# A change to a kernel

A Trainium2 kernel in raw Bass for eight cores. Each change is traced through the code before it is run; then its result is given, and at the end why.

## The inputs

From the reference program:

~~~python
D_MODEL = 2048
BATCH = 1
SEQ = 512
DEPTH = 1
CONV_CH = D_MODEL // 2
ATTN_WIDTH = D_MODEL - CONV_CH
HEAD_DIM = 128
N_HEADS = ATTN_WIDTH // HEAD_DIM
CONV_GROUPS = CONV_CH // HEAD_DIM
CONV_WIDTH = 31
DILATED_PATTERNS = ((128, 1), (512, 4), (2048, 16))
FFN_DIM = 5632
FFN_CONV_WIDTH = 3
IN_COLS = 2 * CONV_CH + 3 * ATTN_WIDTH
RMS_EPS = 1e-6
LN_EPS = 1e-5
NEG_BIG = -1e30
kernel_name = "hybrid_conformer_dilated_attn_encoder"
_drawn_inputs = setup_inputs
def setup_inputs(seed: int = 0) -> dict:
    key = jax.random.key(seed)
    ks = jax.random.split(key, 16)
    f32 = jnp.float32
    nrm = lambda k, shape, scale: jax.random.normal(k, shape, f32) * scale
    return {
        "x": nrm(ks[0], (BATCH, SEQ, D_MODEL), 1.0),
        "norm1_g": 1.0 + nrm(ks[1], (D_MODEL,), 0.02),
        "w_in": nrm(ks[2], (D_MODEL, IN_COLS), D_MODEL ** -0.5),
        "conv_dw_w": nrm(ks[3], (CONV_WIDTH, CONV_CH), CONV_WIDTH ** -0.5),
        "conv_dw_b": nrm(ks[4], (CONV_CH,), 0.01),
        "conv_ln_g": 1.0 + nrm(ks[5], (CONV_CH,), 0.02),
        "conv_ln_b": nrm(ks[6], (CONV_CH,), 0.01),
        "q_norm_g": 1.0 + nrm(ks[7], (HEAD_DIM,), 0.02),
        "k_norm_g": 1.0 + nrm(ks[8], (HEAD_DIM,), 0.02),
        "w_out": nrm(ks[9], (D_MODEL, D_MODEL), D_MODEL ** -0.5),
        "norm2_g": 1.0 + nrm(ks[10], (D_MODEL,), 0.02),
        "w_up": nrm(ks[11], (D_MODEL, 2 * FFN_DIM), D_MODEL ** -0.5),
        "ffn_dw_w": nrm(ks[12], (FFN_CONV_WIDTH, 2 * FFN_DIM), FFN_CONV_WIDTH ** -0.5),
        "ffn_dw_b": nrm(ks[13], (2 * FFN_DIM,), 0.01),
        "w_down": nrm(ks[14], (FFN_DIM, D_MODEL), FFN_DIM ** -0.5),
    }
def setup_inputs(seed=0):
    import zlib
    import numpy as np
    out = dict(_drawn_inputs(seed))
    spreads = {}
    factors = {'norm1_g': 4.828,
     'conv_dw_b': 21.359,
     'conv_ln_g': 16.969,
     'conv_ln_b': 33.968,
     'q_norm_g': 8.0,
     'k_norm_g': 8.0,
     'norm2_g': 4.09,
     'ffn_dw_b': 8.0}
    for name, (base, spread) in spreads.items():
        noise = np.random.default_rng([zlib.crc32(name.encode()), seed]).standard_normal(out[name].shape)
        drawn = base * np.exp(spread * noise) if base else spread * noise
        out[name] = __import__('jax').numpy.asarray(drawn.astype(out[name].dtype))
    for name, factor in factors.items():
        out[name] = (out[name] * factor).astype(out[name].dtype)
    return out
~~~

## The kernel

This version passes the check below. Parts that the changes do not touch are left out, as marked.

~~~python
from contextlib import ExitStack
import numpy as np
import concourse.bass as bass
from concourse import mybir
ALU = mybir.AluOpType
ACT = mybir.ActivationFunctionType
AXIS = mybir.AxisListType
F32 = mybir.dt.float32
F32R = mybir.dt.float32r
FLOAT_MAX = 3.0e38
CORES = 8
P = 128
S = 512
D = 2048
DT = D // P
ROWS = S // CORES
TAPS = 31
HALO = TAPS // 2 + 1
QROWS = ROWS + 2
GROWS = ROWS + 2 * HALO
Q0 = HALO - 1
KEYS = S // P
C = D // 2
CT = C // P
HEADS = 8
HB = 4
F = 5632
FT = F // P
KC = 4
NCOL = 512
HALF = KC // 2 * NCOL
GROUPS = F // NCOL
OUT_COLS = D // NCOL
RMS_EPS, LN_EPS = 1e-6, 1e-5
PATTERNS = ((128, 1), (512, 4), (2048, 16))
C_OUT = DT // KC * 5 * C // NCOL
C_FFN = C_OUT + DT // KC * OUT_COLS
LATE_DOWN = 3
def with_down(g):
    return 0 < g <= GROUPS - LATE_DOWN
def gate_chunk(g):
    return C_FFN if g == 0 else value_end(g - 1) + with_down(g - 1)
def value_end(g):
    return gate_chunk(g) + (2 * DT // KC + OUT_COLS - 1 if with_down(g) else 2 * DT // KC)
def down_end(g):
    if with_down(g + 1):
        return value_end(g + 1) + 1
    return value_end(GROUPS - 1) + OUT_COLS * (g - GROUPS + LATE_DOWN + 1)
CHUNKS = down_end(GROUPS - 1)
UNITS = 2 * CHUNKS
LEAD = 4
SPLITS = 5
WARM_UP = 7
FIRST = 8
BASE_SLOTS = 4
TOKEN_SLOTS = 6
P_G1 = 0
P_G2 = P_G1 + DT
P_CW = P_G2 + DT
P_CB = P_CW + CT * TAPS
P_LG = P_CB + CT
P_LB = P_LG + CT
P_QG = P_LB + CT
P_KG = P_QG + 1
P_FW = P_KG + 1
P_FB = P_FW + 2 * FT * 3
P_ALL = P_FB + 2 * FT
K_ID = 0
K_DIST = K_ID + P
K_LOGN = K_DIST + S
K_MEAN = K_LOGN + S
K_GMASK = K_MEAN + 1
K_QMASK = K_GMASK + 1
K_SUM = K_QMASK + 1
K_ALL = K_SUM + QROWS
SLOPES = [-2.0 ** (-8.0 * (h + 1) / HEADS) for h in range(HEADS)]
# ... lines 77 to 93 left out
        for kg in range(4):
            plan.append(("up_value", g, kg, GROUPS + g))
            if with_down(g):
                plan.append(("down", g - 1, g - 1, kg))
    for g in range(GROUPS - LATE_DOWN, GROUPS):
        plan += [("down", g, g, n) for n in range(OUT_COLS)]
    assert len(plan) == CHUNKS
    return plan
S_TOKENS = BASE_SLOTS
S_KEY_ROWS, S_KEY_HIGH, S_KEY_LOW, S_CONV, S_V_HIGH, S_V_LOW, S_MIX = range(
    S_TOKENS + TOKEN_SLOTS, S_TOKENS + TOKEN_SLOTS + 7)
SLOTS = S_MIX + 1
SLOT_ORDER = [0, 1, 2, 4, 5, S_V_HIGH, S_V_LOW, S_CONV, 3, S_KEY_ROWS, 6, 7, 8, 9, S_KEY_HIGH, S_KEY_LOW]
LATER_ORDER = SLOT_ORDER + [S_MIX]
RESIDUAL_AFTER = C_OUT + len(SLOT_ORDER)
def slot_plan():
    used, last, plan = [0] * SLOTS, {}, []
    for c in range(CHUNKS):
        if c < C_OUT:
            slot = c % BASE_SLOTS
        elif c < C_OUT + len(SLOT_ORDER):
            slot = SLOT_ORDER[c - C_OUT]
        else:
            slot = LATER_ORDER[(c - C_OUT - len(SLOT_ORDER)) % len(LATER_ORDER)]
        used[slot] += 1
        plan.append((slot, used[slot], last.get(slot)))
        last[slot] = c
    return plan
def hybrid_encoder_layer(nc, x_t, x_rows, w_in, w_out, w_up, w_down, params, consts, out):
    plan, slots = chunk_plan(), slot_plan()
    with ExitStack() as ctx:
        def sem(name):
            return ctx.enter_context(nc.semaphore(name))
        start = -(-nc.sbuf_base // 32) * 32
        def place(name, shape, dt, offset):
            size = 4 * int(np.prod(shape[1:]))
            assert offset % 32 == 0 and start + offset + size <= nc.sbuf_usable_end, (
                name, start + offset + size - nc.sbuf_usable_end)
            return nc.alloc_sbuf_tensor_at(name, shape, dt, offset=start + offset), -(-(offset + size) // 32) * 32
# ... lines 133 to 152 left out
        def place_slot(slot, offset):
            raw_slots[slot], end = place(f"w_raw{slot}", [P, KC * NCOL], F32, offset)
            return end
# ... lines 156 to 161 left out
        x_raw, _ = place("x_raw", [P, DT, S], F32, o)
# ... lines 163 to 168 left out
        x_sq, _ = place("x_squares", [P, DT, S], F32, r)
# ... lines 170 to 172 left out
        k_sq, _ = place("k_squares", [P, KEYS, NCOL], F32, r)
# ... lines 174 to 188 left out
        assert e <= o
        place_slot(S_V_HIGH, r)
        place_slot(S_V_LOW, r + slot_bytes)
        up_rows, e = place("up_rows", [P, 2, NCOL], F32, ffn_first)
        down_rows, _ = place("down_rows", [P, 2, NCOL], F32, ffn_first)
        up_conv, e = place("up_conv", [P, 2, KC * ROWS], F32, e)
        gate_act, e = place("gate_act", [P, KC * ROWS], F32, e)
        gated, e = place("gated", [P, KC * ROWS], F32, e)
        assert e <= ffn_first + slot_bytes
        hid, e = place("hidden_parts", [P, 2, KC, 2 * ROWS], F32R, ffn_second)
        up_mid, e = place("up_middle_tap", [P, 2, KC * ROWS], F32, e)
        square_out, e = place("square_out", [P, NCOL], F32, e)
        assert e <= ffn_second + slot_bytes
        last = place_slot(S_CONV, o)
        glu_t, o = place("glu_t", [P, CT, GROWS], F32, o)
        q_sq, _ = place("q_squares", [P, C], F32, o)
        conv_rows, o = place("conv_rows", [P, C], F32, o)
        conv, o = place("conv", [P, CT, QROWS], F32, o)
        assert last <= o
        q_rows, _ = place("q_rows", [P, C], F32, o)
        last = place_slot(S_MIX, o)
        mix_high, o = place("mix_high", [P, DT, QROWS], F32R, o)
        tap_prod, e = place("tap_products", [P, 2, KC, QROWS], F32, o)
        prod_sum, e = place("tap_product_sum", [P, KC, QROWS], F32, e + 4 * HB * QROWS)
        mix_low, o = place("mix_low", [P, DT, QROWS], F32R, o)
        assert e <= o and last <= o
        res, last = place("residual_rows", [P, D], F32, o)
        q_high, o = place("q_high", [P, HEADS, QROWS], F32R, o)
        q_low, o = place("q_low", [P, HEADS, QROWS], F32R, o)
        bias, o = place("bias", [P, S], F32, o)
        probs, o = place("probs", [P, 2, S], F32, o)
        assert last <= o
        acc = ctx.enter_context(nc.psum_tensor("acc", [P, 4, S], F32))
        turn = ctx.enter_context(nc.psum_tensor("turn", [P, 2, S], F32))
        side = ctx.enter_context(nc.psum_tensor("side", [P, 2, S], F32))
        score, attn_o = side[:, 0, :], side[:, 1, :]
        ident = con[:, K_ID:K_ID + P]
        def param(c):
            return par[:, c:c + 1]
        def raw(c):
            return raw_slots[slots[c][0]]
        def tokens(j):
            return x_first[:, j, :] if j < FIRST else x_raw[:, j, :]
        def v_tile(b, hh, blk):
            if b:
                return (t[:, hh, P * blk:P * (blk + 1)] for t in (late_high, late_low))
            return (t[:, blk, P * hh:P * (hh + 1)] for t in (v_high, v_low))
        def v_rows(b, part, blk):
            if b:
                return (late_high, late_low)[part][:, :, P * blk:P * (blk + 1)]
            return (v_high, v_low)[part][:, blk, :].rearrange("p (h n) -> p h n", n=P)
        def by_head(rows):
            return rows.rearrange("p (h n) -> p h n", n=P)
        def tiles(bank, width):
            return bank[:, 0:KC * width].rearrange("p (t n) -> p t n", n=width)
        def flat_tiles(t):
            return t.rearrange("p (t n) -> p t n", n=ROWS)
# ... lines 246 to 261 left out
        conv_turned, conv_rows_ready, centred, ln_squared, ln_ready, ln_turned, swish_done = (sem(n) for n in (
            "conv_turned", "conv_rows_ready", "centred", "ln_squared", "ln_ready", "ln_turned", "swish_done"))
        conv_high_ready, conv_low_ready = sem("conv_high_ready"), sem("conv_low_ready")
        q_rows_ready, q_squared, q_scaled, q_turned, q_high_ready, q_low_ready = (sem(n) for n in (
            "q_rows_ready", "q_squared", "q_scaled", "q_turned", "q_high_ready", "q_low_ready"))
# ... lines 267 to 269 left out
        bias_ready, score_made, max_ready, exp_done, sum_inverted, probs_ready = (sem(n) for n in (
            "bias_ready", "score_made", "max_ready", "exp_done", "sum_inverted", "probs_ready"))
        probs_turned, probs_high_ready, probs_low_ready = (sem(n) for n in (
            "probs_turned", "probs_high_ready", "probs_low_ready"))
        pv_done, heads_high_ready, heads_low_ready = sem("pv_done"), sem("heads_high_ready"), sem("heads_low_ready")
# ... lines 275 to 281 left out
        def arrivals(c):
            return 16 * slots[c][1]
        def splits_for(u):
            return u + 1 + min(u + 1, KC // 2)
        def unit_after(stage, i):
            return 2 * max(c for c in range(CHUNKS) if plan[c][0:2] == (stage, i)) + 2
        X_SPLIT = (None, None, None, None, 3, 3, 8, 9)
        X_SQUARE = {2: (0, 1), 8: (2,), 9: (3,)}
        SQUARED = (0, 1, 4, 5, 6, 2, 7, 3)
        X_ADD, X_STATS = {8: (1, 4), 9: (5, 6), 12: (2,), 14: (7, 3)}, 16
        ADDED = sum(X_ADD.values(), ())
        K_OUT = 17
        GLU_END = [unit_after("gate", j) for j in range(2)]
        GLU_TURN = [u + 1 for u in GLU_END]
        CONV = {30: 2, 31: 3, 36: 4, 37: 3, 46: 3, 47: 3,
                50: 4, 51: 2, 58: 1, 59: 3, 64: 2, 65: 1, 70: 1}
        Q_END = [unit_after("q", j) for j in range(2)]
        Q_NORM = [Q_END[0], Q_END[1] + 1]
        Q_TURN = [Q_END[0] + 2, Q_END[1] + 3]
        K_SQUARE, K_PREP, K_SCALE, K_TURN = (24, 72), (25, 72), (29, 73), ((31, 36), (74, 75))
        SCORE = [[64, 65, 66, 70], [75, 76, 77, 78]]
        PROBS = [[66, 68, 70, 72], [77, 78, 79, 82]]
        PV = [[73, 73, 74, 74], [81, 82, 84, 87]]
        LN_TURN, LN_BACK = (71, 72), 74
        X2_ADD = [2 * (C_OUT + 3 * OUT_COLS + n + 1) for n in range(OUT_COLS)]
        X2_TURN = [u + 2 for u in X2_ADD]
        UP_END = [(2 * gate_chunk(g) + 8, 2 * value_end(g)) for g in range(GROUPS)]
        UP_TURN = [(gate + 2, value + 2) for gate, value in UP_END]
        UP_TAPS = [[[turned + t // (part + 1) for t in range(KC)] for part, turned in enumerate(UP_TURN[g])]
                   for g in range(GROUPS)]
        UP_LAST_TAP = [[taps[-1] + 1 for taps in UP_TAPS[g]] for g in range(GROUPS)]
        GATE_ACT = [last[0] + 3 for last in UP_LAST_TAP]
        GATED = [last[1] for last in UP_LAST_TAP]
        HID_HIGH = [max(gated + 3, 2 * down_end(g - 2) if g >= 2 else 0) for g, gated in enumerate(GATED)]
        HID_LOW = [high + 1 for high in HID_HIGH]
        DOWN_END = [2 * (down_end(GROUPS - 2) + n + 1) for n in range(OUT_COLS - 1)]
        def token_scale(blk):
            return root[:, N_X, blk:blk + 1]
        block = ctx.enter_context(nc.Block())
        @block.sync
        def _(sp):
            def fetch(c):
# ... lines 324 to 340 left out
                if c == 0:
                    for half, arrived in enumerate((first_in, w_arrived[slot])):
                        cols = slice(HALF * half, HALF * (half + 1))
                        fetch_x(half)
                        sp.dma_start(raw(c)[:, cols], w[kg, n][:, cols]).then_inc(arrived, 16)
                elif c == CHUNKS - 1:
                    sp.dma_start(raw(c)[:, 0:HALF], w[kg, n][:, 0:HALF]).then_inc(last_in, 16)
# ... lines 348 to 350 left out
            def fetch_x(pair):
                at = slice(2 * pair, 2 * pair + 2)
                rows = x_first[:, at, :] if at.stop <= FIRST else x_raw[:, at, :]
                sp.dma_start(rows, x_t[:, at, :]).then_inc(x_in[pair], 16)
            sp.dma_start(par[:, 0:P_G2], params[:, 0:P_G2]).then_inc(gain_in, 16)
            fetch(0)
# ... lines 357 to 374 left out
        def _(act):
            count = {"prod": 0}
            def activate(*args, **kwargs):
                return nc.scalar.activation(*args, **kwargs)
            def split_high(u):
                if u >= UNITS:
                    return
                c, half = u // 2, u % 2
                if u == UNITS - 2:
                    act.wait_ge(last_in, 16)
                elif half == 0 or c == CHUNKS - 1:
                    act.wait_ge(w_arrived[slots[c][0]], arrivals(c))
                if u >= SPLITS:
                    act.wait_ge(unit_done, u - SPLITS + 1)
                activate(w_high[:, u % SPLITS, :], raw(c)[:, HALF * half:HALF * (half + 1)], ACT.Copy
                         ).then_inc(w_high_ready, 1)
            def x_high(pair):
                at = slice(2 * pair, 2 * pair + 2)
                act.wait_ge(x_in[pair], 16)
                for j in (2 * pair, 2 * pair + 1):
                    activate(h_high[:, j, :], tokens(j), ACT.Copy, scale=param(P_G1 + j)).then_inc(h_high_ready, 1)
                if 2 * pair >= FIRST:
                    activate(x_sq[:, at, :], x_raw[:, at, :], ACT.Square).then_inc(x_squared, 1)
            def x_square_first(pair):
                at = slice(2 * pair, 2 * pair + 2)
                activate(x_sq[:, at, :], x_first[:, at, :], ACT.Square).then_inc(x_squared, 1)
            def take_root(n, rows, width):
                act.wait_ge(mean_ready[n], 1)
                activate(std[0:rows, n, 0:width], mean_sq[0:rows, n, 0:width], ACT.Sqrt).then_inc(std_ready[n], 1)
            def head(b, hh):
                e = HB * b + hh
                p = probs[0:QROWS, e % 2, :]
                act.wait_ge(max_ready, e + 1)
                activate(p, p, ACT.Exp, bias=neg_max[0:QROWS, e % 2:e % 2 + 1], scale=-1.0,
                         accum_out=row_sum[0:QROWS, e % 2:e % 2 + 1]).then_inc(exp_done, 1)
                act.wait_ge(sum_inverted, e + 1)
                activate(p, p, ACT.Copy, scale=row_inv[0:QROWS, e % 2:e % 2 + 1]).then_inc(probs_ready, 1)
            def conv_products(amount):
                for _ in range(amount):
# ... lines 414 to 426 left out
            def attention(b, u):
                if u == K_SQUARE[b]:
                    act.wait_ge(k_rows_ready, KEYS * (b + 1))
                    if b:
                        act.wait_ge(score_made, HB)
                    activate(k_sq[:], k_rows[:], ACT.Square).then_inc(k_squared, 1)
                if u == K_PREP[b]:
                    take_root((N_K0, N_K1)[b], P, KEYS * HB)
                for hh in range(HB):
                    if u == K_TURN[b][hh // 2]:
                        act.wait_ge(k_turned, HB * b + hh + 1)
                        activate(k_high[:, hh, :], turn[:, hh % 2, :], ACT.Copy, scale=qk_gain[:, 0:1]
                                 ).then_inc(k_high_ready, 1)
                for hh in range(HB):
                    if u == PROBS[b][hh]:
                        act.wait_ge(probs_turned, HB * b + hh + 1)
                        if b and hh == 0:
                            act.wait_ge(pv_done, 1)
                        activate(probs_t_high[:, hh, :], turn[:, hh % 2, 0:KEYS * QROWS], ACT.Copy
                                 ).then_inc(probs_high_ready, 1)
                for hh in range(HB):
                    if u == SCORE[b][hh]:
                        head(b, hh)
                if u == PV[b][-1]:
                    act.wait_ge(pv_done, b + 1)
                    activate(mix_high[:, CT + HB * b:CT + HB * (b + 1), :], tiles(attn_o, QROWS), ACT.Copy
                             ).then_inc(heads_high_ready, 1)
            def up_out(g, part, u):
                act.wait_ge(unit_done, u)
                act.wait_ge(up_scale_ready, 1)
                if g:
                    act.wait_ge(up_turned, 2 * g - 1 + part)
                activate(up_rows[0:QROWS, part, :], side[0:QROWS, part, :], ACT.Copy,
                         scale=up_scale[0:QROWS, :]).then_inc(up_ready, 1)
            def up_first_taps(g, part, t):
                f, tile, at = FT * part + KC * g + t, slice(ROWS * t, ROWS * (t + 1)), QROWS * t
                if t == 0:
                    act.wait_ge(up_turned, 2 * g + part + 1)
                    if g:
                        act.wait_ge(hidden_ready, g)
                activate(up_conv[:, part, tile], turn[:, part, at:at + ROWS], ACT.Identity,
                         scale=param(P_FW + 3 * f), bias=param(P_FB + f))
                activate(up_mid[:, part, tile], turn[:, part, at + 1:at + 1 + ROWS], ACT.Copy,
                         scale=param(P_FW + 3 * f + 1)).then_inc(up_first, 1)
            def down_out(n):
                act.wait_ge(unit_done, 2 * (down_end(GROUPS - 2) + n + 1))
                if n >= 2:
                    act.wait_ge(down_summed, n - 1)
                activate(down_rows[:, n % 2, :], acc[:, n, :], ACT.Copy).then_inc(down_ready, 1)
            act.wait_ge(zeros_ready, 1)
            activate(std[:, 0, 0:1], bias[:, 0:1], ACT.Copy).then_inc(tables_ready, 1)
            act.wait_ge(gain_in, 16)
            for j in range(KC):
# ... lines 480 to 485 left out
                cols = slice(NCOL * (j % 2), NCOL * (j % 2 + 1))
                activate(w_high[:, j // 2, cols], raw(0)[:, NCOL * j:NCOL * (j + 1)], ACT.Copy).then_inc(w_high_ready, 1)
            x_high(2)
            x_high(3)
            for u in range(2, LEAD):
                split_high(u)
            for u in range(UNITS):
# ... lines 493 to 507 left out
                for j in range(2):
                    if u == GLU_END[j]:
                        act.wait_ge(unit_done, u)
                        if j:
                            act.wait_ge(glu_ready, j)
                        activate(gate_sig[0:GROWS, :], side[0:GROWS, 1, :], ACT.Sigmoid,
                                 scale=root[0:GROWS, N_X, 0:1]).then_inc(sig_ready, 1)
                    if u == GLU_TURN[j]:
                        act.wait_ge(glu_turned, j + 1)
                        activate(glu_t[:, KC * j:KC * (j + 1), :], tiles(turn[:, j, :], GROWS), ACT.Copy
                                 ).then_inc(glu_t_ready, 1)
                    if u == Q_END[j]:
                        act.wait_ge(unit_done, u)
                        activate(q_rows[0:QROWS, NCOL * j:NCOL * (j + 1)], side[0:QROWS, j, :], ACT.Copy,
                                 scale=root[0:QROWS, N_X, KEYS:KEYS + 1]).then_inc(q_rows_ready, 1)
                        act.wait_ge(q_rows_ready, j + 1)
                        activate(q_sq[0:QROWS, NCOL * j:NCOL * (j + 1)], q_rows[0:QROWS, NCOL * j:NCOL * (j + 1)],
                                 ACT.Square).then_inc(q_squared, 1)
                    if u == Q_NORM[j]:
                        take_root((N_Q0, N_Q1)[j], QROWS, HB)
                    if u == Q_TURN[j]:
                        act.wait_ge(q_turned, j + 1)
                        activate(q_high[:, HB * j:HB * (j + 1), :], tiles(turn[:, j, :], QROWS), ACT.Copy
                                 ).then_inc(q_high_ready, 1)
                for m in range(2):
                    if u == LN_TURN[m]:
                        act.wait_ge(conv_turned, m + 1)
                        activate(conv_rows[0:QROWS, NCOL * m:NCOL * (m + 1)], attn_o[0:QROWS, :], ACT.Copy,
                                 accum_out=ln_sum[0:QROWS, m:m + 1]).then_inc(conv_rows_ready, 1)
                for b in range(2):
                    attention(b, u)
                if u in CONV:
                    conv_products(CONV[u])
                for m in range(2):
                    half = slice(NCOL * m, NCOL * (m + 1))
                    if u == LN_TURN[1] + 1:
                        act.wait_ge(centred, 1)
                        if m:
                            act.wait_ge(ln_squared, m)
                        activate(conv[0:QROWS].rearrange("p t n -> p (t n)")[:, 0:NCOL], conv_rows[0:QROWS, half],
                                 ACT.Square, accum_out=ln_sq[0:QROWS, m:m + 1]).then_inc(ln_squared, 1)
                    if u == LN_BACK:
                        act.wait_ge(ln_turned, m + 1)
                        for t in range(KC):
                            activate(conv[:, KC * m + t, :], tiles((attn_o, score)[m], QROWS)[:, t, :], ACT.Silu,
                                     scale=param(P_LG + KC * m + t), bias=param(P_LB + KC * m + t)
                                     ).then_inc(swish_done, 1)
                        act.wait_ge(swish_done, KC * (m + 1))
                        activate(mix_high[:, KC * m:KC * (m + 1), :], conv[:, KC * m:KC * (m + 1), :], ACT.Copy
                                 ).then_inc(conv_high_ready, 1)
                if u == LN_TURN[1] + 1:
# ... lines 559 to 594 left out
                for g in range(GROUPS):
# ... lines 596 to 604 left out
                    if u == HID_HIGH[g]:
                        act.wait_ge(hidden_ready, g + 1)
                        if g >= 2:
                            act.wait_ge(unit_done, 2 * down_end(g - 2))
                        activate(hid[:, g % 2, :, 0:ROWS], flat_tiles(gated[:]), ACT.Copy).then_inc(hid_high_ready, 1)
            down_out(OUT_COLS - 1)
        @block.vector
        def _(dve):
            v = nc.vector
            count = {"newton": 0, "small": 0, "conv": 0}
            def newton_inc(ins):
                ins.then_inc(newton_step, 1)
                count["newton"] += 1
                return count["newton"]
            def small_inc(ins):
                ins.then_inc(small_step, 1)
                count["small"] += 1
                return count["small"]
            def split_low(u):
                if u >= UNITS:
                    return
                half = u % 2
                dve.wait_ge(w_high_ready, splits_for(u))
                v.tensor_tensor(w_low[:, u % SPLITS, :], raw(u // 2)[:, HALF * half:HALF * (half + 1)],
                                w_high[:, u % SPLITS, :].bitcast(F32), ALU.subtract).then_inc(w_low_ready, 1)
            def add_squares(pair):
                n = ADDED.index(pair)
                dve.wait_ge(x_squared, max(SQUARED.index(pair), SQUARED.index(0)) + 1)
                if n:
                    dve.wait_ge(x_added, n)
                v.tensor_tensor(x_sq[:, 0:2, :], x_sq[:, 0:2, :], x_sq[:, 2 * pair:2 * pair + 2, :], ALU.add
                                ).then_inc(x_added, 1)
            def x_low(j):
                dve.wait_ge(h_high_ready, j + 1)
                if j >= FIRST:
                    dve.wait_ge(x_squared, SQUARED.index(j // 2) + 1)
                v.scalar_tensor_tensor(out=h_low[:, j, :], in0=tokens(j), scalar=param(P_G1 + j),
                                       in1=h_high[:, j, :].bitcast(F32), op0=ALU.mult, op1=ALU.subtract
                                       ).then_inc(h_low_ready, 1)
            def finish_root(n, rows, width):
                r, step, mean = root[0:rows, n, 0:width], newton[0:rows, 0:width], mean_sq[0:rows, n, 0:width]
                dve.wait_ge(std_ready[n], 1)
                at = newton_inc(v.reciprocal(r, std[0:rows, n, 0:width]))
                dve.wait_ge(newton_step, at)
                at = newton_inc(v.tensor_tensor(step, r, r, ALU.mult))
                dve.wait_ge(newton_step, at)
                at = newton_inc(v.tensor_tensor(step, step, mean, ALU.mult))
                dve.wait_ge(newton_step, at)
                at = newton_inc(v.tensor_scalar(step, step, -0.5, 1.5, ALU.mult, ALU.add))
                dve.wait_ge(newton_step, at)
                v.tensor_tensor(r, r, step, ALU.mult).then_inc(root_ready[n], 1)
                dve.wait_ge(root_ready[n], 1)
            def mean_from(n, src, rows, width, scale, eps):
                v.tensor_scalar(mean_sq[0:rows, n, 0:width], src, scale, eps, ALU.mult, ALU.add).then_inc(mean_ready[n], 1)
            def head_means(n, squares, rows, width):
                at = small_inc(v.tensor_reduce(sums[0:rows, 0:width], squares, AXIS.X, ALU.add))
                dve.wait_ge(small_step, at)
                mean_from(n, sums[0:rows, 0:width], rows, width, 1.0 / P, RMS_EPS)
            def conv_taps(amount):
                for _ in range(amount):
# ... lines 665 to 690 left out
                    else:
                        dve.wait_ge(prod_used, made)
                        dve.wait_ge(tap_done, KC * (n + 1))
                        v.tensor_tensor(conv[:, half, :], conv[:, half, :], prod_sum[:], ALU.add).then_inc(conv_done, 1)
            def head_bias(e):
                v.scalar_tensor_tensor(out=bias[0:QROWS, :], in0=con[0:QROWS, K_DIST:K_DIST + S], scalar=SLOPES[e],
                                       in1=con[0:QROWS, K_LOGN:K_LOGN + S], op0=ALU.mult, op1=ALU.add
                                       ).then_inc(bias_ready, 1)
            def head(b, hh):
# ... lines 700 to 706 left out
                v.tensor_tensor_reduce(p, score[0:QROWS, :], bias[0:QROWS, :], -1.0, FLOAT_MAX, ALU.add, ALU.min,
                                       neg_max[0:QROWS, e % 2:e % 2 + 1]).then_inc(max_ready, 1)
                if e + 1 < HEADS:
                    dve.wait_ge(max_ready, e + 1)
                    head_bias(e + 1)
                dve.wait_ge(exp_done, e + 1)
                v.reciprocal(row_inv[0:QROWS, e % 2:e % 2 + 1], row_sum[0:QROWS, e % 2:e % 2 + 1]
                             ).then_inc(sum_inverted, 1)
            def attention(b, u):
                if u == K_PREP[b]:
                    dve.wait_ge(k_squared, b + 1)
                    head_means((N_K0, N_K1)[b], k_sq[:].rearrange("p b (h n) -> p (b h) n", n=P), P, KEYS * HB)
                if u == K_SCALE[b]:
                    n = (N_K0, N_K1)[b]
                    finish_root(n, P, KEYS * HB)
                    rows = k_rows[:].rearrange("p b (h n) -> p (b h) n", n=P)
                    v.tensor_tensor(rows, rows, root[:, n, :].unsqueeze(2).broadcast_to([P, KEYS * HB, P]), ALU.mult
                                    ).then_inc(k_scaled, 1)
                for hh in range(HB):
                    if u == K_TURN[b][hh // 2]:
                        dve.wait_ge(k_high_ready, HB * b + hh + 1)
                        v.scalar_tensor_tensor(out=k_low[:, hh, :], in0=turn[:, hh % 2, :], scalar=qk_gain[:, 0:1],
                                               in1=k_high[:, hh, :].bitcast(F32), op0=ALU.mult, op1=ALU.subtract
                                               ).then_inc(k_low_ready, 1)
                for hh in range(HB):
                    if u == PROBS[b][hh]:
                        dve.wait_ge(probs_high_ready, HB * b + hh + 1)
                        v.tensor_tensor(probs_t_low[:, hh, :], turn[:, hh % 2, 0:KEYS * QROWS],
                                        probs_t_high[:, hh, :].bitcast(F32), ALU.subtract).then_inc(probs_low_ready, 1)
                for hh in range(HB):
                    if u == SCORE[b][hh]:
                        head(b, hh)
                if u == PV[b][-1]:
                    dve.wait_ge(heads_high_ready, b + 1)
                    at = slice(CT + HB * b, CT + HB * (b + 1))
                    v.tensor_tensor(mix_low[:, at, :], tiles(attn_o, QROWS), mix_high[:, at, :].bitcast(F32),
                                    ALU.subtract).then_inc(heads_low_ready, 1)
            def up_taps(g, part):
                tap = 2 * g + part
                dve.wait_ge(up_first, KC * (tap + 1))
                for t in range(KC):
                    f = FT * part + KC * g + t
                    y = up_conv[:, part, ROWS * t:ROWS * (t + 1)]
                    v.scalar_tensor_tensor(out=y, in0=turn[:, part, QROWS * t + 2:QROWS * t + 2 + ROWS],
                                           scalar=param(P_FW + 3 * f + 2), in1=y, op0=ALU.mult, op1=ALU.add
                                           ).then_inc(up_tap, 1)
                dve.wait_ge(up_tap, KC * (tap + 1))
                v.tensor_tensor(up_conv[:, part, :], up_conv[:, part, :], up_mid[:, part, :], ALU.add
                                ).then_inc(up_summed, 1)
            v.memset(bias[:], 0.0).then_inc(zeros_ready, 1)
            dve.wait_ge(gain_in, 16)
            for j in range(KC):
# ... lines 759 to 763 left out
                v.tensor_tensor(w_low[:, j // 2, cols], raw(0)[:, NCOL * j:NCOL * (j + 1)],
                                w_high[:, j // 2, cols].bitcast(F32), ALU.subtract).then_inc(w_low_ready, 1)
            for j in range(4, 8):
                x_low(j)
            for u in range(2, LEAD):
                split_low(u)
            for u in range(UNITS):
# ... lines 771 to 794 left out
                for j in range(2):
                    if u == GLU_END[j]:
                        dve.wait_ge(sig_ready, j + 1)
                        if j:
                            dve.wait_ge(glu_turned, j)
                        v.scalar_tensor_tensor(out=glu_rows[0:GROWS, :], in0=side[0:GROWS, 0, :],
                                               scalar=glu_scale[0:GROWS, :], in1=gate_sig[0:GROWS, :],
                                               op0=ALU.mult, op1=ALU.mult).then_inc(glu_ready, 1)
                for j in range(2):
                    at = slice(HB * j, HB * (j + 1))
                    if u == Q_NORM[j]:
                        n, cols = (N_Q0, N_Q1)[j], slice(NCOL * j, NCOL * (j + 1))
                        dve.wait_ge(q_squared, j + 1)
                        head_means(n, q_sq[0:QROWS, cols].rearrange("p (h n) -> p h n", n=P), QROWS, HB)
                        finish_root(n, QROWS, HB)
                        rows = q_rows[0:QROWS, cols].rearrange("p (h n) -> p h n", n=P)
                        v.tensor_tensor(rows, rows, root[0:QROWS, n, 0:HB].unsqueeze(2).broadcast_to([QROWS, HB, P]),
                                        ALU.mult).then_inc(q_scaled, 1)
                        if j == 0:
                            head_bias(0)
                    if u == Q_TURN[j]:
                        dve.wait_ge(q_high_ready, j + 1)
                        v.tensor_tensor(q_low[:, at, :], tiles(turn[:, j, :], QROWS), q_high[:, at, :].bitcast(F32),
                                        ALU.subtract).then_inc(q_low_ready, 1)
                for b in range(2):
                    attention(b, u)
                if u in CONV:
                    conv_taps(CONV[u])
                if u == LN_TURN[1]:
                    dve.wait_ge(conv_rows_ready, 2)
                    at = small_inc(v.tensor_tensor(ln_mean[0:QROWS, :], ln_sum[0:QROWS, 0:1], ln_sum[0:QROWS, 1:2],
                                                   ALU.add))
                    dve.wait_ge(small_step, at)
                    at = small_inc(v.tensor_scalar(ln_mean[0:QROWS, :], ln_mean[0:QROWS, :], 1.0 / C, None, ALU.mult))
                    dve.wait_ge(small_step, at)
                    v.tensor_scalar(conv_rows[0:QROWS, :], conv_rows[0:QROWS, :], ln_mean[0:QROWS, :], None,
                                    ALU.subtract).then_inc(centred, 1)
                if u == LN_TURN[1] + 1:
# ... lines 833 to 890 left out
            for n in range(OUT_COLS):
                dve.wait_ge(down_summed, n + 1)
                cols = slice(NCOL * n, NCOL * (n + 1))
                v.tensor_tensor(res[0:QROWS, cols], res[0:QROWS, cols], turn[0:QROWS, n % 2, :] if n < 2 else
                                side[0:QROWS, n % 2, :], ALU.add).then_inc(out_ready, 1)
        @block.tensor
        def _(pe):
            mm = nc.tensor.matmul
            def multiply(u, bank, high, low, first, last):
                for j in range(KC // 2):
                    wh, wl = (w[:, u % SPLITS, NCOL * j:NCOL * (j + 1)] for w in (w_high, w_low))
                    mm(bank, high(j), wh, start=first and j == 0, stop=False)
                    mm(bank, high(j), wl, start=False, stop=False)
                    done = mm(bank, low(j), wh, start=False, stop=last and j == KC // 2 - 1)
                return done
            def turn_rows(bank, rows, cols):
                for t in range(KC):
                    last = nc.tensor.transpose(tiles(bank, rows.shape[0])[:, t, :], rows[:, cols + P * t:cols + P * (t + 1)],
                                               con[0:rows.shape[0], K_ID:K_ID + rows.shape[0]])
                return last
            def down_sum(n):
                pe.wait_ge(down_ready, n + 1)
                if n < 2:
                    pe.wait_ge(up_tap, KC * (2 * GROUPS - 1 + n))
                else:
                    pe.wait_ge(up_ready, 2 * GROUPS - 3 + n)
                dst = turn[0:QROWS, n % 2, :] if n < 2 else side[0:QROWS, n % 2, :]
                mm(dst, con[:, K_SUM:K_SUM + QROWS], down_rows[:, n % 2, :], start=True, stop=True
                   ).then_inc(down_summed, 1)
            def side_work(u):
                if u == X_STATS:
                    pe.wait_ge(const_in, 16)
                    pe.wait_ge(x_added, DT // 2)
                    for col, token in enumerate([P * blk for blk in range(KEYS)] + [Q0]):
                        last = mm(turn[:, 0, col:col + 1], x_sq[:, 0, token:token + P], con[:, K_MEAN:K_MEAN + 1],
                                  start=True, stop=True)
                    last.then_inc(stats_made, 1)
                for j in range(2):
                    if u == GLU_TURN[j]:
                        pe.wait_ge(glu_ready, j + 1)
                        if j == 0:
                            pe.wait_ge(mean_ready[N_X], 1)
                        else:
                            pe.wait_ge(k_low_ready, HB)
                        turn_rows(turn[:, j, :], glu_rows[0:GROWS, :], 0).then_inc(glu_turned, 1)
                for j in range(2):
                    if u == Q_TURN[j]:
                        pe.wait_ge(q_scaled, j + 1)
                        if j == 0:
                            pe.wait_ge(k_low_ready, HB)
                        else:
                            pe.wait_ge(probs_low_ready, HB)
                        turn_rows(turn[:, j, :], q_rows[0:QROWS, :], NCOL * j).then_inc(q_turned, 1)
                for b in range(2):
                    attention(b, u)
                for m in range(2):
                    if u == LN_TURN[m]:
                        pe.wait_ge(conv_done, m + 1)
                        if m == 0:
                            pe.wait_ge(q_rows_ready, 2)
                        else:
                            pe.wait_ge(conv_rows_ready, m)
                        for t in range(KC):
                            last = nc.tensor.transpose(attn_o[0:QROWS, P * t:P * (t + 1)], conv[:, KC * m + t, :], ident)
                        last.then_inc(conv_turned, 1)
                    if u == LN_BACK:
                        pe.wait_ge(ln_ready, 1)
                        if m:
                            pe.wait_ge(max_ready, HB)
                        else:
                            pe.wait_ge(heads_low_ready, 1)
                        turn_rows((attn_o, score)[m], conv_rows[0:QROWS, :], NCOL * m).then_inc(ln_turned, 1)
                if u in X2_TURN:
                    m = X2_TURN.index(u)
                    pe.wait_ge(x2_ready, m + 1)
                    if m < 2:
                        pe.wait_ge(probs_low_ready, 2 * HB - 1 + m)
                    else:
                        pe.wait_ge(h2_low_ready, KC * (m - 1))
                    turn_rows(turn[:, m % 2, :], res[0:QROWS, :], NCOL * m).then_inc(x2_turned, 1)
                for g in range(GROUPS):
                    for part in range(2):
                        if u == UP_TURN[g][part]:
# ... lines 974 to 976 left out
                            else:
                                pe.wait_ge(up_tap, KC * (2 * g - 1 + part))
                            turn_rows(turn[:, part, :], up_rows[0:QROWS, part, :], 0).then_inc(up_turned, 1)
            def attention(b, u):
                for hh in range(HB):
# ... lines 982 to 996 left out
                for hh in range(HB):
                    e = HB * b + hh
                    if u == PROBS[b][hh]:
# ... lines 1000 to 1006 left out
                        else:
                            pe.wait_ge(probs_low_ready, e - 1)
                        turn_rows(turn[:, hh % 2, :], probs[0:QROWS, e % 2, :], 0).then_inc(probs_turned, 1)
                for hh in range(HB):
                    e = HB * b + hh
                    if u == SCORE[b][hh]:
                        pe.wait_ge(k_low_ready, e + 1)
                        pe.wait_ge(q_low_ready, b + 1)
                        if e:
                            pe.wait_ge(max_ready, e)
                        if e == HB:
                            pe.wait_ge(swish_done, CT)
                        out_rows = score[0:QROWS, :]
                        mm(out_rows, q_high[:, e, :], k_high[:, hh, :], start=True, stop=False)
                        mm(out_rows, q_high[:, e, :], k_low[:, hh, :], start=False, stop=False)
                        mm(out_rows, q_low[:, e, :], k_high[:, hh, :], start=False, stop=True).then_inc(score_made, 1)
                for hh in range(HB):
                    if u == PV[b][hh]:
                        pe.wait_ge(probs_low_ready, HB * b + hh + 1)
                        if hh == 0:
                            pe.wait_ge(v_low_ready, KEYS * (b + 1))
                            if b:
                                pe.wait_ge(swish_done, KC)
                            else:
                                pe.wait_ge(conv_rows_ready, 2)
                        dst = tiles(attn_o, QROWS)[:, hh, :]
                        for blk in range(KEYS):
                            vh, vl = v_tile(b, hh, blk)
                            ph, pl = (t[:, hh, QROWS * blk:QROWS * (blk + 1)] for t in (probs_t_high, probs_t_low))
                            mm(dst, vh, ph, start=blk == 0, stop=False)
                            mm(dst, vh, pl, start=False, stop=False)
                            last = mm(dst, vl, ph, start=False, stop=blk == KEYS - 1)
                        if hh == HB - 1:
                            last.then_inc(pv_done, 1)
            pe.wait_ge(zeros_ready, 1)
            for _ in range(WARM_UP):
                mm(turn[:, 1, :], bias[:, 0:P], bias[:], start=True, stop=True)
            for u in range(UNITS):
                stage, i, kg, n = plan[u // 2]
# ... lines 1046 to 1086 left out
                elif stage in ("up_gate", "up_value"):
# ... lines 1088 to 1090 left out
                    if first:
                        if i:
                            pe.wait_ge(up_ready, 2 * i - 1 + part)
                        elif part == 0:
                            pe.wait_ge(max_ready, HEADS)
                        else:
                            pe.wait_ge(heads_low_ready, 2)
# ... lines 1098 to 1128 left out
    for col, at, rows in ((K_GMASK, first, GROWS), (K_QMASK, first + Q0, QROWS)):
# ... lines 1130 to 1132 left out
def channel_major(a):
    a = np.ascontiguousarray(a)
    a = a.reshape(1, -1) if a.ndim == 1 else a
    k, n = a.shape
    return a.reshape(k, n // P, P).transpose(2, 1, 0).reshape(P, -1)
def chunked(w):
    w = np.asarray(w)
    k, n = w.shape
    return np.ascontiguousarray(w.reshape(k // (KC * P), KC, P, n // NCOL, NCOL).transpose(0, 3, 2, 1, 4)).reshape(
        k // (KC * P), n // NCOL, P, KC * NCOL)
def kernel(x, norm1_g, w_in, conv_dw_w, conv_dw_b, conv_ln_g, conv_ln_b, q_norm_g, k_norm_g, w_out, norm2_g,
# ... lines 1144 to 1150 left out
    rows = np.asarray(x)[0]
    inputs = []
    for core in range(CORES):
# ... lines 1154 to 1161 left out
    args = [nc.dram_tensor(f"{n}_dram", a.shape, F32, kind="ExternalInput").ap() for n, a in inputs[0].items()]
    out = nc.dram_tensor("out_dram", (ROWS, D), F32, kind="ExternalOutput").ap()
# ... lines 1164 to 1168 left out
~~~

## The check

Each version is built for the chip and then run in the instruction-level simulator with its race detector on. The run must end, and the outputs must be finite and agree with the reference within bounds. A version can fail by a data race, a semaphore race, a deadlock, NaN or inf, wrong values, a read of memory that it has not written, or a refusal by the build. The simulator fills memory that was never written with NaN and refuses most reads of bytes that still belong to an earlier tile.

## Change 1, to the kernel above

~~~diff
--- before.py
+++ after.py
@@ -103,7 +103,7 @@
 S_KEY_ROWS, S_KEY_HIGH, S_KEY_LOW, S_CONV, S_V_HIGH, S_V_LOW, S_MIX = range(
     S_TOKENS + TOKEN_SLOTS, S_TOKENS + TOKEN_SLOTS + 7)
 SLOTS = S_MIX + 1
-SLOT_ORDER = [0, 1, 2, 4, 5, S_V_HIGH, S_V_LOW, S_CONV, 3, S_KEY_ROWS, 6, 7, 8, 9, S_KEY_HIGH, S_KEY_LOW]
+SLOT_ORDER = [0, 1, S_V_HIGH, S_V_LOW, 2, 4, 5, S_CONV, 3, S_KEY_ROWS, 6, 7, 8, 9, S_KEY_HIGH, S_KEY_LOW]
 LATER_ORDER = SLOT_ORDER + [S_MIX]
 RESIDUAL_AFTER = C_OUT + len(SLOT_ORDER)
 def slot_plan():
@@ -205,7 +205,7 @@
         conv_rows, o = place("conv_rows", [P, C], F32, o)
         conv, o = place("conv", [P, CT, QROWS], F32, o)
         assert last <= o
-        q_rows, _ = place("q_rows", [P, C], F32, o)
+        q_first, _ = place("q_rows_first", [P, NCOL], F32, o)
         last = place_slot(S_MIX, o)
         mix_high, o = place("mix_high", [P, DT, QROWS], F32R, o)
         tap_prod, e = place("tap_products", [P, 2, KC, QROWS], F32, o)
@@ -217,6 +217,8 @@
         q_low, o = place("q_low", [P, HEADS, QROWS], F32R, o)
         bias, o = place("bias", [P, S], F32, o)
         probs, o = place("probs", [P, 2, S], F32, o)
+        q_second, _ = place("q_rows_second", [P, NCOL], F32, o)
+        q_rows = (q_first, q_second)
         assert last <= o
         acc = ctx.enter_context(nc.psum_tensor("acc", [P, 4, S], F32))
         turn = ctx.enter_context(nc.psum_tensor("turn", [P, 2, S], F32))
@@ -293,16 +295,16 @@
         K_OUT = 17
         GLU_END = [unit_after("gate", j) for j in range(2)]
         GLU_TURN = [u + 1 for u in GLU_END]
-        CONV = {30: 2, 31: 3, 36: 4, 37: 3, 46: 3, 47: 3,
-                50: 4, 51: 2, 58: 1, 59: 3, 64: 2, 65: 1, 70: 1}
+        CONV = {25: 2, 30: 2, 31: 3, 36: 4, 37: 3, 46: 1, 47: 3,
+                50: 4, 51: 3, 58: 1, 59: 4, 64: 1, 65: 1}
         Q_END = [unit_after("q", j) for j in range(2)]
         Q_NORM = [Q_END[0], Q_END[1] + 1]
         Q_TURN = [Q_END[0] + 2, Q_END[1] + 3]
         K_SQUARE, K_PREP, K_SCALE, K_TURN = (24, 72), (25, 72), (29, 73), ((31, 36), (74, 75))
-        SCORE = [[64, 65, 66, 70], [75, 76, 77, 78]]
-        PROBS = [[66, 68, 70, 72], [77, 78, 79, 82]]
-        PV = [[73, 73, 74, 74], [81, 82, 84, 87]]
-        LN_TURN, LN_BACK = (71, 72), 74
+        SCORE = [[61, 64, 65, 66], [75, 76, 77, 78]]
+        PROBS = [[64, 65, 66, 69], [77, 78, 79, 82]]
+        PV = [[71, 71, 71, 71], [81, 82, 84, 87]]
+        LN_TURN, LN_BACK = (70, 71), 73
         X2_ADD = [2 * (C_OUT + 3 * OUT_COLS + n + 1) for n in range(OUT_COLS)]
         X2_TURN = [u + 2 for u in X2_ADD]
         UP_END = [(2 * gate_chunk(g) + 8, 2 * value_end(g)) for g in range(GROUPS)]
@@ -518,10 +520,10 @@
                                  ).then_inc(glu_t_ready, 1)
                     if u == Q_END[j]:
                         act.wait_ge(unit_done, u)
-                        activate(q_rows[0:QROWS, NCOL * j:NCOL * (j + 1)], side[0:QROWS, j, :], ACT.Copy,
+                        activate(q_rows[j][0:QROWS, :], side[0:QROWS, j, :], ACT.Copy,
                                  scale=root[0:QROWS, N_X, KEYS:KEYS + 1]).then_inc(q_rows_ready, 1)
                         act.wait_ge(q_rows_ready, j + 1)
-                        activate(q_sq[0:QROWS, NCOL * j:NCOL * (j + 1)], q_rows[0:QROWS, NCOL * j:NCOL * (j + 1)],
+                        activate(q_sq[0:QROWS, NCOL * j:NCOL * (j + 1)], q_rows[j][0:QROWS, :],
                                  ACT.Square).then_inc(q_squared, 1)
                     if u == Q_NORM[j]:
                         take_root((N_Q0, N_Q1)[j], QROWS, HB)
@@ -532,7 +534,7 @@
                 for m in range(2):
                     if u == LN_TURN[m]:
                         act.wait_ge(conv_turned, m + 1)
-                        activate(conv_rows[0:QROWS, NCOL * m:NCOL * (m + 1)], attn_o[0:QROWS, :], ACT.Copy,
+                        activate(conv_rows[0:QROWS, NCOL * m:NCOL * (m + 1)], score[0:QROWS, :], ACT.Copy,
                                  accum_out=ln_sum[0:QROWS, m:m + 1]).then_inc(conv_rows_ready, 1)
                 for b in range(2):
                     attention(b, u)
@@ -807,7 +809,7 @@
                         dve.wait_ge(q_squared, j + 1)
                         head_means(n, q_sq[0:QROWS, cols].rearrange("p (h n) -> p h n", n=P), QROWS, HB)
                         finish_root(n, QROWS, HB)
-                        rows = q_rows[0:QROWS, cols].rearrange("p (h n) -> p h n", n=P)
+                        rows = q_rows[j][0:QROWS, :].rearrange("p (h n) -> p h n", n=P)
                         v.tensor_tensor(rows, rows, root[0:QROWS, n, 0:HB].unsqueeze(2).broadcast_to([QROWS, HB, P]),
                                         ALU.mult).then_inc(q_scaled, 1)
                         if j == 0:
@@ -940,18 +942,18 @@
                             pe.wait_ge(k_low_ready, HB)
                         else:
                             pe.wait_ge(probs_low_ready, HB)
-                        turn_rows(turn[:, j, :], q_rows[0:QROWS, :], NCOL * j).then_inc(q_turned, 1)
+                        turn_rows(turn[:, j, :], q_rows[j][0:QROWS, :], 0).then_inc(q_turned, 1)
                 for b in range(2):
                     attention(b, u)
                 for m in range(2):
                     if u == LN_TURN[m]:
                         pe.wait_ge(conv_done, m + 1)
                         if m == 0:
-                            pe.wait_ge(q_rows_ready, 2)
+                            pe.wait_ge(max_ready, HB)
                         else:
                             pe.wait_ge(conv_rows_ready, m)
                         for t in range(KC):
-                            last = nc.tensor.transpose(attn_o[0:QROWS, P * t:P * (t + 1)], conv[:, KC * m + t, :], ident)
+                            last = nc.tensor.transpose(score[0:QROWS, P * t:P * (t + 1)], conv[:, KC * m + t, :], ident)
                         last.then_inc(conv_turned, 1)
                     if u == LN_BACK:
                         pe.wait_ge(ln_ready, 1)
@@ -1028,7 +1030,7 @@
                             if b:
                                 pe.wait_ge(swish_done, KC)
                             else:
-                                pe.wait_ge(conv_rows_ready, 2)
+                                pe.wait_ge(q_rows_ready, 2)
                         dst = tiles(attn_o, QROWS)[:, hh, :]
                         for blk in range(KEYS):
                             vh, vl = v_tile(b, hh, blk)
~~~

### Trace

1. Hunks in order.
 - `SLOT_ORDER`: S_V_HIGH and S_V_LOW move to places 2 and 3; slots 2, 4, 5 move to places 4 to 6.
 - `q_rows` becomes `q_first` (old address) plus `q_second` (after `probs`), 2048 bytes each.
 - `CONV`, `SCORE[0]`, `PROBS[0]`, `PV[0]`, `LN_TURN`, `LN_BACK` get new units.
 - ACT, DVE and PE use `q_rows[j]`.
 - LN_TURN transposes write `score` (side bank 0) instead of `attn_o` (side bank 1); ACT reads `score`.
 - Waits: LN_TURN m=0 waits `max_ready, HB`, no longer `q_rows_ready, 2`; PV b=0 waits `q_rows_ready, 2`, no longer `conv_rows_ready, 2`.

2. SLOT_ORDER. There are still 16 distinct entries, so `used` and `arrivals` stay consistent. Chunk 40 takes slot 0, 41 slot 1, 42 S_V_HIGH, 43 S_V_LOW, 44 slot 2, 45 slot 4, 46 slot 5, 47 S_CONV as before. Does v_high still have readers when chunk 42 lands? b=0 PV is its reader, now at unit 71, well before unit 84 consumes chunk 42. The waits by which `fetch` frees a slot are left out, so whether they are keyed by slot is not visible. No printed line keys them by position.

3. q placement. mix_high is 16·66·4 = 4224 bytes. q_first covers bytes 0 to 2047 of it. Heads b=0 write `mix_high[:, 8:12]`, bytes 2112 to 3167: disjoint. The old second half (2048 to 4095) would have met this write, so its move matters. q_second follows q_high 2112 + q_low 2112 + bias 2048 + probs 4096 = 10368 bytes past mix_low; `res` ends at 8192, so it does not reach q_second. Nothing printed is placed later. x_raw may lie there, but its readers belong to the first units. The build limit total cannot be formed, since the earlier placements are left out; 2048 bytes is the growth.

4. New operands. `turn_rows(turn[:, j, :], q_rows[j][0:QROWS, :], 0)` slices columns 0 to 511 of a 512-column tile. ACT, DVE and PE all use F32 SBUF operands; the transpose writes PSUM. First write is ACT's at Q_END[j], then `q_rows_ready` before the square, `q_squared` before DVE, `q_scaled` before PE. All rows 0 to 65 are written before being read.

5. CONV count. Old: 2+3+4+3+3+3+4+2+1+3+2+1+1 = 32. New: 2+2+3+4+3+1+3+4+3+1+4+1+1 = 32. Both mean 16 steps per half. After unit 46 the total is 15 in both, so the second half (steps 16 on) still starts at 47. Unit 25 is new: is glu_t half 0 written by then? ACT writes it at GLU_TURN[0], earlier in the same loop body than `conv_products`. The plan is left out. Two eight-unit blocks after an eight-unit k block would give GLU_END 24 and GLU_TURN 25; K_SQUARE 24 suits that order. A later GLU_END would deadlock, but nothing shows one.

6. Where is Q_END[1]? In the passing code, ACT at 71 waits conv_turned 1, PE waits `q_rows_ready, 2`, and ACT makes that at Q_END[1]; hence Q_END[1] ≤ 71. PE's Q_TURN[1] waits probs_low_ready 4, whose PROBS was at 72 and comes later in the loop body, so Q_TURN[1] ≥ 73 and Q_END[1] ≥ 70. `unit_after` is even, so it is 70; Q_NORM 71, Q_TURN 73.

7. SCORE[0] at 61. PE waits `q_low_ready, 1`, made after Q_TURN[0] = Q_END[0]+2. The passing code only shows Q_TURN[0] ≤ 64. With q1 and most of k1 sharing the last units up to 72, q0 would end at 58 and turn at 60; that order is inferred. Were Q_TURN[0] above 61, PE would wait on itself.

8. Probs by hand. Unit 61: score 0, heads give probs_ready 1. Unit 64: PE turns probs 0, then score 1 after max_ready 1. Unit 65: turn 1, then score 2 into probs[0], already turned at 64. Unit 66: turn 2 after probs_low_ready 1, then score 3 into probs[1], turned at 65. Unit 69: turn 3 after probs_low_ready 2. ACT and DVE also run PROBS before SCORE, so every wait looks backwards. The first b=0 waits of PROBS are left out.

9. LN into score. PE at 70 waits conv_done 1 and max_ready 4; DVE's head 3 at 66 is the last reader of scores b=0, and max_ready increments on that read. At 71, m=1 waits conv_rows_ready 1, ACT's read of the bank. At 73 m=1 writes score again: the wait is only max_ready 4 plus `ln_ready`, but ln_ready m loop order places that wait first, and LN data pass through conv_rows_ready 2 at DVE (`dve.wait_ge(conv_rows_ready, 2)`, then centred). So ACT's second read precedes. The Trainium skill's PSUM page asks for guards per bank and quadrant; these waits give them.

10. PV at 71. attn_o is also q half 1's accumulation bank. `pe.wait_ge(q_rows_ready, 2)` follows ACT's read at 70, so it closes. The old conv_rows_ready wait is not needed, since LN no longer uses this bank. At 73, LN_BACK m=0 waits heads_low_ready 1, DVE's read at 71. v_low_ready 4 for b=0 is needed two units earlier; v0's plan is unseen, though k1 and q1 fill the units up to 72 and v1 can follow.

11. Deadlock at 70 and 71. PE 70: conv_done 1 by 47, max_ready 4 by 66. ACT 70: q1 rows, then conv_rows half 0. PE 71: four PV, pv_done 1, then transposes m=1. ACT 71: take_root (DVE mean), LN read, heads copy. DVE 71: q norm, mix_low, then LN mean. No engine waits on a later item of its own.

12. Overlays. q_sq shares conv_rows. Half 1 is read by DVE at 71 before ACT overwrites it at 71, because ACT's `take_root` waits `mean_ready[N_Q1]` first, incremented after the reduce. Half 0 is covered by N_Q0. mix_low heads b=0 occupy bytes 2112 to 3167, exactly the gap of 4·HB·QROWS = 1056 between tap_prod (ends 2112) and prod_sum (starts 3168). mix_high[0:8], which covers q_first, is written at 73 by ACT, after it waited q_turned 1.

13. Tail. LN squares at 72 and LN_BACK at 73 keep the old spacing. SCORE[1] at 75 waits swish_done 8, made by ACT at 73. Q_TURN[1] at 73 finds q_scaled 2 from 71 and probs_low_ready 4 from 69.

14. Weighing. Every printed dependency closes. The riskiest new access is the PV write to side bank 1 at unit 71, closed by `pe.wait_ge(q_rows_ready, 2)`. Remaining doubt sits in the unseen plan (units 25 and 61), the unseen fetch waits and the SBUF limit. The forecast is a pass.

Verdict before the run: it passes the check (chance of passing: 77 in 100).

### Result

The version passed the check. It also gave the right result on a Trainium2 chip.

## Why change 1 passed

A near version failed with a data race:

~~~text
RaceCondition: Single-core race (core 0)
WRITE(mix_high_116) without proper synchronization with prior op WRITE(q_rows_114) which is DVE instruction #331, but this WRITE is only synchronized with DVE instructions through #325.
Prior Instruction I-2859 : DVE TensorTensor wait:S[root_ready3]>=1 out=[dt.float32@q_rows_114_set+512:[[1024, 66], [1, 512]]] in=[dt.float32@q_rows_114_set+512:[[1024, 66], [1, 512]], dt.float32@inverse_root_55_set+48:[[112, 66], [1, 4], [0, 128]]] op=AluOpType.mult  update:S[q_scaled]++1
[cut]
~~~

From that version to this one:

~~~diff
--- before.py
+++ after.py
@@ -206,5 +206,5 @@
         conv, o = place("conv", [P, CT, QROWS], F32, o)
         assert last <= o
-        q_rows, _ = place("q_rows", [P, C], F32, o)
+        q_first, _ = place("q_rows_first", [P, NCOL], F32, o)
         last = place_slot(S_MIX, o)
         mix_high, o = place("mix_high", [P, DT, QROWS], F32R, o)
@@ -218,4 +218,6 @@
         bias, o = place("bias", [P, S], F32, o)
         probs, o = place("probs", [P, 2, S], F32, o)
+        q_second, _ = place("q_rows_second", [P, NCOL], F32, o)
+        q_rows = (q_first, q_second)
         assert last <= o
         acc = ctx.enter_context(nc.psum_tensor("acc", [P, 4, S], F32))
@@ -519,8 +521,8 @@
                     if u == Q_END[j]:
                         act.wait_ge(unit_done, u)
-                        activate(q_rows[0:QROWS, NCOL * j:NCOL * (j + 1)], side[0:QROWS, j, :], ACT.Copy,
+                        activate(q_rows[j][0:QROWS, :], side[0:QROWS, j, :], ACT.Copy,
                                  scale=root[0:QROWS, N_X, KEYS:KEYS + 1]).then_inc(q_rows_ready, 1)
                         act.wait_ge(q_rows_ready, j + 1)
-                        activate(q_sq[0:QROWS, NCOL * j:NCOL * (j + 1)], q_rows[0:QROWS, NCOL * j:NCOL * (j + 1)],
+                        activate(q_sq[0:QROWS, NCOL * j:NCOL * (j + 1)], q_rows[j][0:QROWS, :],
                                  ACT.Square).then_inc(q_squared, 1)
                     if u == Q_NORM[j]:
@@ -808,5 +810,5 @@
                         head_means(n, q_sq[0:QROWS, cols].rearrange("p (h n) -> p h n", n=P), QROWS, HB)
                         finish_root(n, QROWS, HB)
-                        rows = q_rows[0:QROWS, cols].rearrange("p (h n) -> p h n", n=P)
+                        rows = q_rows[j][0:QROWS, :].rearrange("p (h n) -> p h n", n=P)
                         v.tensor_tensor(rows, rows, root[0:QROWS, n, 0:HB].unsqueeze(2).broadcast_to([QROWS, HB, P]),
                                         ALU.mult).then_inc(q_scaled, 1)
@@ -941,5 +943,5 @@
                         else:
                             pe.wait_ge(probs_low_ready, HB)
-                        turn_rows(turn[:, j, :], q_rows[0:QROWS, :], NCOL * j).then_inc(q_turned, 1)
+                        turn_rows(turn[:, j, :], q_rows[j][0:QROWS, :], 0).then_inc(q_turned, 1)
                 for b in range(2):
                     attention(b, u)
~~~

The change is safest to doubt at unit 71. `PV[0]` now ends there, so ACT copies the b=0 heads into `mix_high[:, 8:12]`, bytes 2112 to 3167, while DVE scales the second q half in the same unit (Q_NORM[1]).

The near version has this schedule but keeps one `q_rows` under `mix_high`, with its second half at bytes 2048 to 4095. The message names the DVE multiply at `q_rows_114_set+512`, the second half, after `root_ready3`. The mix_high writer is cut off; likely it is the heads copy, since the other printed writes of `mix_high` come at LN_BACK 73 or later, after ACT's `act.wait_ge(q_turned, j + 1)`. "Through #325" fits ACT's last DVE sync being `mean_ready` in `take_root`: counting back from #331 over the five `finish_root` instructions gives #325 for `mean_from`.

The original kernel shared the bytes too, but its heads copy ran at 74, after ACT had waited for q_turned 2 at 73.

Here `q_second, _ = place("q_rows_second", ...)`, placed after `probs`, removes the overlap. `q_first` spans 0 to 2047 and clears the heads copy. Code and message give the rule: overlapping bytes written by two engines need a semaphore path. This version also gave the right result on the chip.

The trace in hindsight. Step 3 decided it: heads at 2112 to 3167 against the old half at 2048 to 4095, "so its move matters". Step 12 completed it for q_first, and step 6 rightly fixed Q_END[1] at 70.

Step 10 is false in "LN no longer uses this bank": only the LN_TURN transposes left it; `turn_rows((attn_o, score)[m], ...)` still writes attn_o for m=0 at 73, which the step itself then closes with heads_low_ready 1.

Step 14 ranks the PV write as riskiest, though the near run points to q_second.

Steps 2, 5, 7 and 10 leaned on the left-out plan, fetch or conv code. The pass settles that units 25 and 61, the slot order and the space sufficed.

To carry over. When a schedule edit moves a write earlier, recompute the byte ranges of buffers overlaid on its target and check that a semaphore the writer has already waited on covers their last write and read.
